# A change to a kernel

A Trainium2 kernel in Tile for eight cores. Each change is traced through the code before it is run; then its result is given, and at the end why.

## The inputs

From the reference program:

~~~python
D_MODEL = 1024
BATCH = 1
SEQ = 2048
DEPTH = 1
N_META = 16
D_MIX = D_MODEL
GLA_HEADS = 4
GLA_DK = D_MIX // 4 // GLA_HEADS
GLA_DV = D_MIX // 2 // GLA_HEADS
GLA_RANK = 16
GLA_TAU = 16.0
GLA_CHUNK = 64
GLA_PAD = GLA_CHUNK - N_META
SWA_HEADS = 8
SWA_KV_HEADS = 2
SWA_GROUP = SWA_HEADS // SWA_KV_HEADS
SWA_HD = D_MIX // 2 // SWA_HEADS
SWA_WINDOW = 128
SWA_BLOCK = 128
ROPE_DIM = SWA_HD // 4
ROPE_THETA = 500000.0
D_FF = 4 * D_MODEL
EPS = 1e-5
IN_SIZES = (GLA_HEADS * GLA_DK,
            GLA_HEADS * GLA_DK,
            GLA_HEADS * GLA_DV,
            GLA_HEADS * GLA_DV,
            GLA_RANK,
            SWA_HEADS * SWA_HD,
            SWA_KV_HEADS * SWA_HD,
            SWA_KV_HEADS * SWA_HD)
D_IN = sum(IN_SIZES)
kernel_name = "hybrid_gla_swa_sink_meta_layer"
_drawn_inputs = setup_float32
def setup_float32(seed: int = 0) -> dict:
    key = jax.random.key(0)
    ks = jax.random.split(key, 14)
    f32 = jnp.float32
    nrm = lambda k, shape, s: jax.random.normal(k, shape, f32) * s
    return {
        "x": nrm(ks[0], (BATCH, SEQ, D_MODEL), 1.0),
        "meta_tokens": nrm(ks[1], (N_META, D_MODEL), 1.0),
        "norm_mix_w": 1.0 + nrm(ks[2], (DEPTH, D_MODEL), 0.02),
        "w_in": nrm(ks[3], (DEPTH, D_MODEL, D_IN), D_MODEL ** -0.5),
        "w_gate_up": nrm(ks[4], (DEPTH, GLA_RANK, GLA_HEADS * GLA_DK), GLA_RANK ** -0.5),
        "b_gate": nrm(ks[5], (DEPTH, GLA_HEADS * GLA_DK), 0.1),
        "gla_norm_w": 1.0 + nrm(ks[6], (DEPTH, GLA_DV), 0.02),
        "sinks": nrm(ks[7], (DEPTH, SWA_HEADS), 1.0),
        "w_out": nrm(ks[8], (DEPTH, D_MIX, D_MODEL), D_MIX ** -0.5),
        "norm_ff_w": 1.0 + nrm(ks[9], (DEPTH, D_MODEL), 0.02),
        "w_ff1": nrm(ks[10], (DEPTH, D_MODEL, D_FF), D_MODEL ** -0.5),
        "w_ff2": nrm(ks[11], (DEPTH, D_FF, D_MODEL), D_FF ** -0.5),
        "final_norm_w": 1.0 + nrm(ks[12], (D_MODEL,), 0.02),
    }
def setup_float32(seed=0):
    import zlib
    import numpy as np
    out = dict(_drawn_inputs(seed))
    spreads = {}
    factors = {'norm_mix_w': 3.112,
     'b_gate': 2.82,
     'gla_norm_w': 6.356,
     'sinks': 64.0,
     'norm_ff_w': 10.108,
     'final_norm_w': 8.265}
    for name, (base, spread) in spreads.items():
        noise = np.random.default_rng([zlib.crc32(name.encode()), seed]).standard_normal(out[name].shape)
        drawn = base * np.exp(spread * noise) if base else spread * noise
        out[name] = __import__('jax').numpy.asarray(drawn.astype(out[name].dtype))
    for name, factor in factors.items():
        out[name] = (out[name] * factor).astype(out[name].dtype)
    return out
def setup_inputs():
    return {k: jnp.asarray(v).astype(jnp.bfloat16) for k, v in setup_float32(0).items()}
~~~

## The kernel

This version passes the check below.

~~~python
import numpy as np
import ml_dtypes
import concourse.bass as bass
import concourse.tile as tile
from concourse import mybir
from concourse.libnrt import PhysicalAddress, get_dma_mask_from_physical, logical_to_physical_core_id
F32 = mybir.dt.float32
BF = mybir.dt.bfloat16
U16 = mybir.dt.uint16
ACT = mybir.ActivationFunctionType
ALU = mybir.AluOpType
AX = mybir.AxisListType
EPS = 1e-5
NEG = -1e30
GROUPS = [list(range(8))]
def input_shard_spec():
    return {}
def _consts():
    P = 128
    ar = np.arange(P)
    ident = np.eye(P)
    rot = np.zeros((P, P))
    for h in range(2):
        for d in range(8):
            rot[h * 64 + d + 8, h * 64 + d] = -1.0
            rot[h * 64 + d, h * 64 + d + 8] = 1.0
    swap = np.roll(np.eye(P), 64, axis=1)
    rep = np.zeros((P, P))
    for h in range(8):
        for j in range(16):
            rep[j, h * 16 + j] = 1.0
    cmt = (ar[:, None] <= ar[None, :]).astype(float)
    tril = cmt.T.copy()
    vmm = np.zeros((P, 8))
    for h in range(8):
        vmm[h * 16:(h + 1) * 16, h] = 1.0
    parts = dict(cmt=cmt, rot=rot, swap=swap, rep=rep, tril=tril, vmm=vmm)
    offs, o = {}, 0
    for k, v in parts.items():
        offs[k] = (o, o + v.shape[1])
        o += v.shape[1]
    shared = np.concatenate(list(parts.values()), axis=1).astype(ml_dtypes.bfloat16)
    inv = 1.0 / (500000.0 ** (np.arange(0, 16, 2, dtype=np.float64) / 16))
    rope = np.zeros((8, P, 800))
    aux = np.zeros((8, P, 84), np.float32)
    for c in range(8):
        pos = np.concatenate([16 + 256 * c - 128 + np.arange(384), np.arange(16)]).astype(np.float64)
        ang = inv[:, None] * pos[None, :]
        cos = np.ones((64, 400))
        sin = np.zeros((64, 400))
        cos[:8] = cos[8:16] = np.cos(ang)
        sin[:8] = sin[8:16] = np.sin(ang)
        rope[c] = np.concatenate([np.tile(cos, (2, 1)), np.tile(sin, (2, 1))], axis=1)
        w = np.zeros((8, 8))
        for s in range(8):
            for t in range(s + 1, c):
                w[s, t] = 1.0
        w[7, :c] = 1.0
        msk = np.zeros(8)
        msk[:c] = 1.0
        msk[7] = 1.0
        aux[c, :, :64] = w.reshape(-1)
        aux[c, :, 72:80] = msk
        aux[c, :, 81] = NEG if c == 0 else 0.0
    return offs, ident.astype(ml_dtypes.bfloat16), shared, rope.astype(ml_dtypes.bfloat16), aux
def kernel(tc: tile.TileContext, ins: dict, outs: list) -> None:
    nc = tc.nc
    out = outs[0]
    offs, ident_np, shared_np, rope_np, aux_np = _consts()
    ident_d = nc.inline_tensor(ident_np, name="ident_tab")
    shared_d = nc.inline_tensor(shared_np, name="shared_tab")
    rope_d = nc.inline_tensor(rope_np, name="rope_tab")
    aux_d = nc.inline_tensor(aux_np, name="aux_tab")
    NSH = shared_np.shape[1]
    x2 = ins["x"][0]
    w_in = ins["w_in"][0].rearrange("(k p) c -> p k c", p=128)
    w_out = ins["w_out"][0].rearrange("(k p) c -> p k c", p=128)
    w1 = ins["w_ff1"][0].rearrange("(k p) c -> p k c", p=128)
    w2 = ins["w_ff2"][0].rearrange("(k p) c -> p k c", p=128)
    nc.scalar.preload_act_table_set("natural_log_exp_and_others")
    pid = nc.sync.partition_id()
    from contextlib import ExitStack
    with ExitStack() as es:
        cp = es.enter_context(tc.tile_pool(name="cp", bufs=1))
        wk = es.enter_context(tc.tile_pool(name="wk", bufs=2))
        ps = es.enter_context(tc.tile_pool(name="ps", bufs=4, space=bass.MemoryType.PSUM))
        php = es.enter_context(tc.tile_pool(name="ph", bufs=1))
        wp = es.enter_context(tc.tile_pool(name="wp", bufs=1))
        dr = es.enter_context(tc.tile_pool(name="dr", bufs=1, space=bass.MemoryType.DRAM))
        def T(shape, dt=BF, name="t"):
            return cp.tile(shape, dt, name=name)
        def PH(off, shape, dt=BF, name="ph"):
            return php.tile(shape, dt, name=name, offset=off)
        tags = dict(xn=("a2k", 3), fn=("a2k", 3), pts=("a2k", 3), sige=("a2k", 3), sq=("b2k", 2), hsq=("b2k", 2), ptc=("b2k", 2))
        tags["at"] = ("at", 2)
        for n_ in ("og", "qraw", "qt1", "qt2", "oswa", "kt1", "gsq"):
            tags[n_] = ("c1k", 4)
        def W(shape, dt=BF, name="w", bufs=2):
            tag, bufs = tags.get(name, (name, bufs))
            return wk.tile(shape, dt, name=name, tag=tag, bufs=bufs)
        nb = dict(acc=2, tr=2, f=2, o=2)
        def PA(shape=(128, 512), dt=F32, name="pa", tag="acc"):
            return ps.tile(list(shape), dt, name=name, tag=tag, bufs=nb[tag])
        def PT(shape, dt=BF, name="pt", tag="tr"):
            return ps.tile(list(shape), dt, name=name, tag=tag, bufs=nb[tag])
        def PO(shape=(128, 512), dt=F32, name="po"):
            return ps.tile(list(shape), dt, name=name, tag="o", bufs=2)
        V, S, PE, G = nc.vector, nc.scalar, nc.tensor, nc.gpsimd
        wz = T([128, 512], name="wz")
        V.memset(wz[:], 0.0)
        warm = PA(tag="o")
        for _ in range(13):
            PE.matmul(warm[:], lhsT=wz[:, 0:128], rhs=wz[:], start=True, stop=True)
        xo = T([128, 2, 1024], name="xo")
        xhm = PH(24576, [128, 2, 1024], name="xhm")
        for b in range(2):
            nc.sync.dma_start(out=xo[:, b, :], in_=x2[bass.ds(pid * 256 + b * 128, 128), :])
        nc.scalar.dma_start(out=xhm[0:16, 1, :], in_=ins["meta_tokens"][:, :])
        ident = T([128, 128], name="ident")
        nc.scalar.dma_start(out=ident[:], in_=ident_d[:, :])
        vec = T([32, 128], name="vec")
        vec2 = T([32, 128], name="vec2")
        wgu = T([128, 256], name="wgu")
        V.memset(vec[:], 0.0)
        V.memset(vec2[:], 0.0)
        V.memset(wgu[:], 0.0)
        nc.scalar.dma_start(out=vec[0:8, :], in_=ins["norm_mix_w"][0].rearrange("(k p) -> k p", p=128))
        nc.scalar.dma_start(out=vec[8:10, :], in_=ins["b_gate"][0].rearrange("(k p) -> k p", p=128))
        nc.scalar.dma_start(out=wgu[0:16, :], in_=ins["w_gate_up"][0])
        nc.gpsimd.dma_start(out=vec2[0:8, :], in_=ins["norm_ff_w"][0].rearrange("(k p) -> k p", p=128))
        nc.gpsimd.dma_start(out=vec2[8:9, :], in_=ins["gla_norm_w"][:, :])
        sh = T([128, NSH], name="sh")
        def C(k):
            a, b = offs[k]
            return sh[:, a:b]
        wg = {}
        sizes = dict(b=(1536, 2064), a=(0, 512), d=(512, 1024), c=(2064, 2320), e=(1024, 1536))
        held = []
        o = 0
        woff = {}
        for k, (lo, hi) in sizes.items():
            woff[k] = o
            o += 8 * (hi - lo) * 2
        hpid = (pid * 256 + 1920) % 2048
        rope = T([128, 800], name="rope")
        aux = T([128, 84], F32, name="aux")
        for k, (lo, hi) in sizes.items():
            wg[k] = wp.tile([128, 8, hi - lo], BF, name="win_" + k, offset=woff[k])
        snk = T([128, 8], name="snk")
        def load_w(k, a, b):
            return nc.sync.dma_start(out=wg[k][:, :, a:b], in_=w_in[:, :, sizes[k][0] + a:sizes[k][0] + b])
        load_w("b", 0, 128)
        load_w("a", 256, 512)
        nc.sync.dma_start(out=xhm[:, 0, :], in_=x2[bass.ds(hpid, 128), :])
        load_w("d", 0, 512)
        load_w("b", 128, 528)
        nc.sync.dma_start(out=aux[:], in_=aux_d[bass.ds(pid, 1)].rearrange("o p f -> (o p) f"))
        load_w("c", 0, 256)
        nc.sync.dma_start(out=rope[:], in_=rope_d[bass.ds(pid, 1)].rearrange("o p f -> (o p) f"))
        nc.sync.dma_start(out=sh[:], in_=shared_d[:, :])
        load_w("a", 0, 256)
        nc.sync.dma_start(out=snk[:], in_=ins["sinks"][0].partition_broadcast(128))
        held.append(load_w("e", 0, 512).ins)
        wo = wp.tile([128, 8, 1024], BF, name="wo", offset=69888)
        for i in range(2):
            d = nc.sync.dma_start(out=wo[:, :, i * 512:(i + 1) * 512], in_=w_out[:, :, i * 512:(i + 1) * 512])
            held.append(d.ins)
        fnw = T([128, 1024], name="fnw")
        w1t = []
        for i in range(8):
            t = wp.tile([128, 8, 512], BF, name=f"w1_{i}", offset=37120 + i * 8192 if i < 4 else (i - 4) * 8192)
            d = nc.sync.dma_start(out=t[:], in_=w1[:, :, i * 512:(i + 1) * 512])
            w1t.append(t)
            held.append(d.ins)
        held.append(nc.sync.dma_start(out=fnw[:], in_=ins["final_norm_w"][:].partition_broadcast(128)).ins)
        w2off = [86272, 90368, 32768] + [69888 + j * 4096 for j in range(4)] + [37120 + j * 4096 for j in range(8)] + [0]
        w2t = []
        for i in range(16):
            t = wp.tile([128, 2, 1024], BF, name=f"w2_{i}", offset=w2off[i])
            d = nc.sync.dma_start(out=t[:], in_=w2[:, 2 * i:2 * i + 2, :])
            held.append(d.ins)
            w2t.append(t)
        d0 = T([128, 2, 272], name="d0")
        G.memset(d0[:], 1.0)
        for c0 in (0, 128, 256):
            G.memset(d0[:, :, c0:c0 + 1], 0.0)
        bdm = T([128, 256], name="bdm")
        G.memset(bdm[:], 0.0)
        G.memset(bdm[0:64, 0:128], 1.0)
        G.memset(bdm[64:128, 128:256], 1.0)
        epst = T([128, 1], F32, name="epst")
        V.memset(epst[:], EPS)
        onet = T([128, 1], F32, name="onet")
        V.memset(onet[:], 1.0)
        vecT = [T([128, 32], F32, name=f"vecT{i}") for i in range(2)]
        nwc, bg = vecT[0][:, 0:8], vecT[0][:, 8:10]
        nfc, gnc = vecT[1][:, 0:8], vecT[1][:, 8:9]
        def cols():
            pv_ = PT([128, 2, 32])
            for i, v in enumerate((vec, vec2)):
                PE.transpose(pv_[:, i], v[:], ident[0:32, 0:32])
            for i in range(2):
                V.tensor_copy(out=vecT[i][:], in_=pv_[:, i])
            yield
        def keep_warm():
            while True:
                for _ in range(4):
                    PE.matmul(warm[:, 0:256], lhsT=wz[:, 0:128], rhs=wz[:, 0:256], start=True, stop=True)
                yield
        def rstd_of(ms, n, name, rows=128):
            l = W([128, n], F32, name=name + "l", bufs=4 if name == "rx" else 2)
            S.activation(out=l[0:rows], in_=ms, func=ACT.Ln, bias=epst[0:rows])
            r = W([128, n], F32, name=name + "r", bufs=4 if name == "rx" else 2)
            S.activation(out=r[0:rows], in_=l[0:rows], func=ACT.Exp, scale=-0.5)
            return r
        def transposed(dst, src, rows, col, tgs):
            cut = 5
            pt = [PT([128, cut, rows], tag=tgs[0]), PT([128, 8 - cut, rows], tag=tgs[1])]
            for k in range(8):
                PE.transpose(pt[k >= cut][:, k % cut, :], src[0:rows, k * 128:(k + 1) * 128], ident[0:rows, 0:rows])
            yield
            V.tensor_tensor(out=dst[:, 0:cut], in0=pt[0][:], in1=col[:, 0:cut, None].to_broadcast([128, cut, rows]), op=ALU.mult)
            for k in range(cut, 8):
                S.activation(out=dst[:, k], in_=pt[1][:, k - cut, :], func=ACT.Copy, scale=col[:, k:k + 1])
        uT = PH(0, [128, 8, 512], name="uT")
        G.memset(uT[:, :, 400:512], 0.0)
        def load_norm(s):
            rows = 16 if s == 3 else 128
            sq = W([128, 1024], BF, name="sq", bufs=2)
            ss = W([128, 1], F32, name="ss", bufs=4)
            xs = (xhm[:, 0], xo[:, 0], xo[:, 1], xhm[0:16, 1])[s]
            if s in (1, 3):
                S.activation(out=sq[0:rows], in_=xs, func=ACT.Square, scale=1 / 32, accum_out=ss[0:rows])
            else:
                V.scalar_tensor_tensor(out=sq[:], in0=xs, scalar=1 / 1024, in1=xs, op0=ALU.mult, op1=ALU.mult, accum_out=ss[:])
            yield
            r = rstd_of(ss[0:rows], 1, "rx", rows)
            yield
            xn = W([128, 1024], BF, name="xn")
            V.tensor_scalar(out=xn[0:rows], in0=xs, scalar1=r[0:rows], scalar2=None, op0=ALU.mult)
            dst = uT[:, :, s * 128:s * 128 + rows]
            yield from transposed(dst, xn, rows, nwc, (("f", "tr"), ("acc", "tr"), ("o", "f"), ("acc", "tr"))[s])
        def projT(w, c0, lo, hi, dst):
            for k in range(8):
                PE.matmul(dst, lhsT=w[:, k, c0:c0 + 128], rhs=uT[:, k, lo:hi], start=(k == 0), stop=(k == 7))
        def projN(w, c0, n, slot, dst):
            for k in range(8):
                PE.matmul(dst, lhsT=uT[:, k, slot * 128:(slot + 1) * 128], rhs=w[:, k, c0:c0 + n], start=(k == 0), stop=(k == 7))
        s16 = 1.0 / 16.0
        glr = T([128, 272], name="glr")
        zmin = PH(8192, [128, 2, 272], F32, name="zmin")
        zabs = PH(10368, [128, 2, 272], F32, name="zabs")
        B = T([128, 2, 272], F32, name="B")
        def gates_task():
            pl = PA([128, 272])
            projT(wg["b"], 0, 128, 400, pl[:])
            S.copy(out=glr[:], in_=pl[:])
            yield
            pz = [PA([128, 272], tag=("f", "o")[p]) for p in range(2)]
            for p in range(2):
                PE.matmul(pz[p][:], lhsT=wgu[:, p * 128:(p + 1) * 128], rhs=glr[:], start=True, stop=True)
                S.activation(out=zabs[:, p, :], in_=pz[p][:], func=ACT.Abs, bias=bg[:, p:p + 1])
            S.activation(out=zabs[:], in_=zabs[:], func=ACT.Exp, scale=-1.0)
            S.activation(out=zabs[:], in_=zabs[:], func=ACT.Ln, bias=onet[:])
            for p in range(2):
                V.tensor_scalar(out=zmin[:, p, :], in0=pz[p][:], scalar1=bg[:, p:p + 1], scalar2=0.0, op0=ALU.add, op1=ALU.min)
            yield
            V.tensor_tensor(out=zmin[:], in0=zmin[:], in1=zabs[:], op=ALU.subtract)
            V.tensor_tensor_scan(out=B[:].rearrange("p a b -> p (a b)"), data0=d0[:].rearrange("p a b -> p (a b)"), data1=zmin[:].rearrange("p a b -> p (a b)"), initial=0.0, op0=ALU.mult, op1=ALU.add)
        Bo = B[:, :, 0:256]
        B4 = Bo.rearrange("p a (g c) -> p a g c", c=64)
        B2 = Bo.rearrange("p a (g c) -> p a g c", c=128)
        kT = T([128, 2, 272], name="kT")
        vt = T([128, 3, 512], name="vt")
        def gk_task():
            for p in range(2):
                pk = PA([128, 272], tag=("acc", "f")[p])
                projT(wg["a"], 256 + p * 128, 128, 400, pk[:])
                yield
                V.tensor_copy(out=kT[:, p, :], in_=pk[:])
                yield
        def gv_task():
            for i, slot in enumerate((1, 2, 3)):
                pv = PA(tag=("o", "acc", "f")[i])
                projN(wg["d"], 0, 512, slot, pv[:])
                yield
                (V.tensor_copy if i == 1 else S.copy)(out=vt[:, i, :], in_=pv[:])
                yield
        cos, sin = rope[:, 0:400], rope[:, 400:800]
        kd = PH(34912, [128, 2, 384], name="kd")
        G.memset(kd[:, :, 272:384], 0.0)
        kbd = T([128, 2, 2, 400], name="kbd")
        G.memset(kbd[:], 0.0)
        qbd = PH(32864, [128, 2, 4, 2, 64], name="qbd")
        G.memset(qbd[:], 0.0)
        bend = T([128, 2, 3], F32, name="bend")
        Ed = PH(20992, [128, 2, 272], BF, name="Ed")
        ebl = T([128, 2, 2], F32, name="ebl")
        kdn = T([128, 6, 128], name="kdn")
        pay = T([128, 260], name="pay")
        S0c = T([128, 2, 256], name="S0c")
        Sm = T([128, 2, 128], name="Sm")
        gath = PH(28672, [128, 8, 260], name="gath")
        def states():
            V.tensor_scalar(out=bend[:, :, 0:2], in0=B2[:, :, :, 127], scalar1=s16, scalar2=None, op0=ALU.mult)
            V.tensor_scalar(out=bend[:, :, 2:3], in0=B[:, :, 271:272], scalar1=s16, scalar2=None, op0=ALU.mult)
            for p in range(2):
                for i, (lo, hi) in enumerate(((0, 128), (128, 256), (256, 272))):
                    S.activation(out=Ed[:, p, lo:hi], in_=B[:, p, lo:hi], func=ACT.Exp, scale=-s16, bias=bend[:, p, i:i + 1])
            S.activation(out=ebl[:], in_=bend[:, :, 0:2], func=ACT.Exp)
            yield
            ptk = PT([128, 6, 128])
            for p in range(2):
                V.tensor_tensor(out=kd[:, p, 0:272], in0=kT[:, p, :], in1=Ed[:, p, :], op=ALU.mult)
                for i in range(3):
                    PE.transpose(ptk[:, p * 3 + i, :], kd[:, p, i * 128:(i + 1) * 128], ident[:])
            yield
            gt32 = W([128, 2], F32, name="gt32")
            V.tensor_tensor(out=gt32[:], in0=B2[:, :, 0, 127], in1=B2[:, :, 1, 127], op=ALU.add)
            V.tensor_copy(out=pay[:, 256:258], in_=gt32[:])
            V.tensor_tensor(out=pay[:, 258:260], in0=gt32[:], in1=pay[:, 256:258], op=ALU.subtract)
            V.tensor_copy(out=kdn[:, 0:3], in_=ptk[:, 0:3])
            S.copy(out=kdn[:, 3:6], in_=ptk[:, 3:6])
            yield
            pS = [PA(), PA()]
            for i in (0, 1):
                for p in range(2):
                    PE.matmul(pS[i][:, p * 256:(p + 1) * 256], lhsT=kdn[:, p * 3 + i, :], rhs=vt[:, i, p * 256:(p + 1) * 256], start=True, stop=True)
            yield
            V.tensor_tensor(out=S0c[:], in0=pS[0][:].rearrange("p (a c) -> p a c", a=2), in1=bdm[:, None, :].to_broadcast([128, 2, 256]), op=ALU.mult)
            for h in range(2):
                r0, r1 = h * 64, h * 64 + 64
                for p in range(2):
                    last = V.scalar_tensor_tensor(
                        out=pay[r0:r1, p * 128:(p + 1) * 128],
                        in0=S0c[r0:r1, p, h * 128:(h + 1) * 128],
                        scalar=ebl[r0:r1, p, 1:2],
                        in1=pS[1][r0:r1, p * 256 + h * 128:p * 256 + (h + 1) * 128],
                        op0=ALU.mult,
                        op1=ALU.add,
                    )
            for d in held:
                tc.add_manual_dep(d, last.ins.name, mybir.DependencyInfo(mybir.DependencyClass.Sync, mybir.DependencyReason.DATA), reason="exchange first")
            yield
            with tc.collective(replica_groups=GROUPS, shared_outs=[gath[:]], sems=1) as cc:
                (recv,) = cc.sems
                inc = cc.remote_dma_broadcast_einops(gath[:], pay[:], remote_sem=recv, repeat="R p f -> S p R f")
                cc.wait_inc(recv, inc, acquire=[gath[:]])
            pm_ = PA()
            for p in range(2):
                PE.matmul(pm_[:, p * 256:(p + 1) * 256], lhsT=kdn[:, p * 3 + 2, :], rhs=vt[:, 2, p * 256:(p + 1) * 256], start=True, stop=True)
            for h in range(2):
                r0, r1 = h * 64, h * 64 + 64
                S.copy(out=Sm[r0:r1], in_=pm_[r0:r1, :].rearrange("p (a c) -> p a c", a=2)[:, :, h * 128:(h + 1) * 128])
        kraw = T([128, 400], name="kraw")
        kr = T([128, 400], name="kr")
        sv = T([128, 4, 128], name="sv")
        dv = T([128, 2, 128], name="dv")
        def swa_k():
            pk = PA([128, 400], tag="f")
            projT(wg["c"], 0, 0, 400, pk[:])
            S.copy(out=kraw[:], in_=pk[:])
            G.tensor_tensor(out=kr[:], in0=kraw[:], in1=cos, op=ALU.mult)
            yield
            prk = PA([128, 400], tag="f")
            PE.matmul(prk[:], lhsT=C("rot"), rhs=kraw[:], start=True, stop=True)
            t1 = W([128, 400], BF, name="kt1", bufs=1)
            V.tensor_tensor(out=t1[:], in0=prk[:], in1=sin, op=ALU.mult)
            V.tensor_tensor(out=kr[:], in0=kr[:], in1=t1[:], op=ALU.add)
            yield
            psw = PA([128, 400], tag="f")
            PE.matmul(psw[:], lhsT=C("swap"), rhs=kr[:], start=True, stop=True)
            for g in range(2):
                G.tensor_copy(out=kbd[g * 64:g * 64 + 64, g, g, :], in_=kr[g * 64:g * 64 + 64, :])
            S.copy(out=kbd[64:128, 0, 1, :], in_=psw[64:128, :])
            V.tensor_copy(out=kbd[0:64, 1, 0, :], in_=psw[0:64, :])
        def swa_v():
            pv = PA([128, 4, 128], tag="o")
            for s_ in range(4):
                projN(wg["c"], 128, 128, s_, pv[:, s_, :])
                if s_ == 1:
                    yield
            yield
            S.copy(out=sv[:], in_=pv[:])
            G.tensor_tensor(out=dv[:], in0=sv[:, 1:3, :], in1=sv[:, 0:2, :], op=ALU.subtract)
        qT = T([128, 2, 2, 128], name="qT")
        qr = T([128, 2, 4, 128], name="qr")
        def q_task(b):
            lo, hi = 128 + b * 128, 256 + b * 128
            pq = PA([128, 4, 128], tag=("f", "o")[b])
            for i in range(4):
                projT(wg["b"], 16 + i * 128, lo, hi, pq[:, i, :])
                if i == 1:
                    yield
            qraw = W([128, 4, 128], BF, name="qraw")
            S.activation(out=qraw[:], in_=pq[:], func=ACT.Copy, scale=0.125)
            yield
            pq2 = PA([128, 2, 128], tag="o")
            for p in range(2):
                projT(wg["a"], p * 128, lo, hi, pq2[:, p, :])
            yield
            S.activation(out=qT[:, b], in_=pq2[:], func=ACT.Copy, scale=0.125)
            yield
            prq = PA([128, 4, 128], tag=("f", "o")[b])
            PE.matmul(prq[:], lhsT=C("rot"), rhs=qraw[:], start=True, stop=True)
            t2 = W([128, 4, 128], BF, name="qt2")
            G.tensor_tensor(out=t2[:], in0=qraw[:], in1=cos[:, None, lo:hi].to_broadcast([128, 4, 128]), op=ALU.mult)
            yield
            t1 = W([128, 4, 128], BF, name="qt1")
            V.tensor_tensor(out=t1[:], in0=prq[:], in1=sin[:, None, lo:hi].to_broadcast([128, 4, 128]), op=ALU.mult)
            V.tensor_tensor(out=qr[:, b], in0=t1[:], in1=t2[:], op=ALU.add)
        vbd = T([128, 8, 64], name="vbd")
        def meta_v():
            vmm = C("vmm")
            pvm = PA([128, 128], tag="f")
            PE.matmul(pvm[:], lhsT=C("rep"), rhs=sv[:, 3, :], start=True, stop=True)
            for g in range(2):
                V.tensor_tensor(
                    out=vbd[:, g * 4:(g + 1) * 4, :],
                    in0=pvm[:, None, g * 64:(g + 1) * 64].to_broadcast([128, 4, 64]),
                    in1=vmm[:, g * 4:(g + 1) * 4, None].to_broadcast([128, 4, 64]),
                    op=ALU.mult,
                )
            yield
        Dm = PH(14720, [128, 2, 4, 64], F32, name="Dm")
        Eq = PH(18944, [128, 2, 4, 64], BF, name="Eq")
        Ek = PH(19968, [128, 2, 4, 64], BF, name="Ek")
        Eb = PH(22080, [128, 2, 256], BF, name="Eb")
        kk = T([128, 2, 2, 2, 64], name="kk")
        kk1 = T([128, 2, 2, 128], name="kk1")
        q2 = T([128, 2, 256], name="q2")
        cmt = C("cmt")
        ats = [None, None]
        def decays():
            V.tensor_tensor(out=Dm[:], in0=B4, in1=B4[:, :, :, 31:32].to_broadcast([128, 2, 4, 64]), op=ALU.subtract)
            cmd = W([128, 2, 2], F32, name="cmd")
            B22 = Bo.rearrange("p a (g i c) -> p a g i c", i=2, c=64)
            V.tensor_tensor(out=cmd[:], in0=B22[:, :, :, 1, 31], in1=B22[:, :, :, 0, 31], op=ALU.subtract)
            yield
            cm = T([128, 2, 2], F32, name="cm")
            S.activation(out=cm[:], in_=cmd[:], func=ACT.Exp, scale=s16)
            S.activation(out=Ek[:], in_=Dm[:], func=ACT.Exp, scale=-s16)
            S.activation(out=Eq[:], in_=Dm[:], func=ACT.Exp, scale=s16)
            S.activation(out=Eb[:], in_=Bo, func=ACT.Exp, scale=s16)
            yield
            kT4 = kT[:, :, 0:256].rearrange("p a (g c) -> p a g c", c=64)
            V.tensor_tensor(out=kk[:].rearrange("p a b h c -> p a (b h) c"), in0=kT4, in1=Ek[:], op=ALU.mult)
            for p in range(2):
                V.tensor_tensor(out=kk1[:, p, :, 0:64], in0=kk[:, p, :, 0, :], in1=cm[:, p, :, None].to_broadcast([128, 2, 64]), op=ALU.mult)
                G.tensor_copy(out=kk1[:, p, :, 64:128], in_=kk[:, p, :, 1, :])
        def intra(b):
            qTb = qT[:, b].rearrange("p a (g c) -> p a g c", c=64)
            for h in range(2):
                r0, r1 = h * 64, h * 64 + 64
                V.tensor_tensor(out=qbd[r0:r1, :, 2 * b:2 * b + 2, h, :], in0=qTb[r0:r1], in1=Eq[r0:r1, :, 2 * b:2 * b + 2], op=ALU.mult)
            V.tensor_tensor(out=q2[:, :, b * 128:(b + 1) * 128], in0=qT[:, b], in1=Eb[:, :, b * 128:(b + 1) * 128], op=ALU.mult)
            yield
            pa = PA([128, 4, 128], tag="o")
            for p in range(2):
                for i in range(2):
                    lhs = kk[:, p, b, :, :].rearrange("p h c -> p (h c)") if i == 0 else kk1[:, p, b, :]
                    PE.matmul(pa[:, 2 * p:2 * p + 2, i * 64:(i + 1) * 64], lhsT=lhs, rhs=qbd[:, p, b * 2 + i, :, :], start=True, stop=True)
            yield
            at = W([128, 4, 128], BF, name="at")
            ats[b] = at
            V.tensor_tensor(out=at[:], in0=pa[:], in1=cmt[:, None, :].to_broadcast([128, 4, 128]), op=ALU.mult)
        gates = [None, None]
        def out_gate(b):
            pr = PA(tag="f")
            projN(wg["e"], 0, 512, 1 + b, pr[:])
            yield
            e = W([128, 512], F32, name="sige")
            V.tensor_scalar(out=e[:], in0=pr[:], scalar1=-40.0, scalar2=None, op0=ALU.max)
            yield
            t = PH(24576 + b * 2048, [128, 512], F32, name=f"sigt{b}")
            S.activation(out=t[:], in_=e[:], func=ACT.Exp, scale=-1.0)
            S.activation(out=t[:], in_=t[:], func=ACT.Ln, bias=onet[:])
            S.activation(out=t[:], in_=t[:], func=ACT.Exp, scale=-1.0)
            gates[b] = gt = T([128, 4, 128], name=f"gate{b}")
            G.tensor_tensor(out=gt[:].rearrange("p h c -> p (h c)"), in0=e[:], in1=t[:], op=ALU.mult)
        tril = C("tril").bitcast(U16)
        oT = [T([128, 8, 128], name=f"oT{b}") for b in range(2)]
        def swa(b):
            den = W([128, 8], F32, name="den")
            ds = W([128, 8], F32, name="ds")
            pr = W([128, 8, 144], BF, name="prob")
            pts = W([128, 8, 128], BF, name="pts")
            ptc = W([128, 8, 128], BF, name="ptc")
            sc, pc, nm, ptp = [None] * 2, [None] * 2, [None] * 2, [None] * 2
            def scores(g):
                sc[g] = W([128, 4, 144], F32, name="sc", bufs=3)
                pm = PT([128, 4, 16], F32)
                pp = PA([128, 4, 128], tag="acc")
                pc[g] = PA([128, 4, 128], tag="acc")
                for i in range(2):
                    p = 2 * g + i
                    lq = qr[:, b, p, :]
                    PE.matmul(pp[:, 2 * i:2 * i + 2, :], lhsT=lq, rhs=kbd[:, g, :, b * 128:(b + 1) * 128], start=True, stop=True)
                    PE.matmul(pc[g][:, 2 * i:2 * i + 2, :], lhsT=lq, rhs=kbd[:, g, :, (b + 1) * 128:(b + 2) * 128], start=True, stop=True)
                    PE.matmul(pm[:, 2 * i:2 * i + 2, :], lhsT=lq, rhs=kbd[:, g, :, 384:400], start=True, stop=True)
                S.activation(out=sc[g][:, :, 0:128], in_=pp[:], func=ACT.Identity, bias=aux[:, 81 + b:82 + b])
                S.copy(out=sc[g][:, :, 128:144], in_=pm[:])
            def maxes(g):
                hs = slice(4 * g, 4 * g + 4)
                V.copy_predicated(out=sc[g][:, :, 0:128], mask=tril[:, None, :].to_broadcast([128, 4, 128]), data=pc[g][:])
                mx = W([128, 4], F32, name="mx")
                V.tensor_reduce(out=mx[:], in_=sc[g][:], axis=AX.X, op=ALU.max)
                V.tensor_tensor(out=mx[:], in0=mx[:], in1=snk[:, hs], op=ALU.max)
                nm[g] = W([128, 4], F32, name="nm")
                V.tensor_scalar(out=nm[g][:], in0=mx[:], scalar1=-1.0, scalar2=None, op0=ALU.mult)
                V.tensor_tensor(out=ds[:, hs], in0=snk[:, hs], in1=mx[:], op=ALU.subtract)
            def exps(g):
                ptp[g] = PT([128, 4, 128])
                for h in range(4):
                    S.activation(out=pr[:, 4 * g + h, :], in_=sc[g][:, h, :], func=ACT.Exp, bias=nm[g][:, h:h + 1], accum_out=den[:, 4 * g + h:4 * g + h + 1])
                    PE.transpose(ptp[g][:, h, :], pr[:, 4 * g + h, 0:128], ident[:])
            def probsT(g):
                hs = slice(4 * g, 4 * g + 4)
                S.copy(out=pts[:, hs], in_=ptp[g][:])
                V.tensor_tensor(out=ptc[:, hs], in0=ptp[g][:], in1=cmt[:, None, :].to_broadcast([128, 4, 128]), op=ALU.mult)
            scores(0)
            yield
            maxes(0)
            yield
            scores(1)
            yield
            maxes(1)
            yield
            exps(0)
            yield
            exps(1)
            prm = W([128, 8, 16], BF, name="prm")
            G.tensor_copy(out=prm[:], in_=pr[:, :, 128:144])
            S.activation(out=ds[:], in_=ds[:], func=ACT.Exp)
            yield
            probsT(0)
            yield
            probsT(1)
            V.tensor_tensor(out=den[:], in0=den[:], in1=ds[:], op=ALU.add)
            V.reciprocal(out=den[:], in_=den[:])
            ptm = PT([128, 128])
            PE.transpose(ptm[:], prm[:].rearrange("p h c -> p (h c)"), ident[:])
            pms = W([128, 128], BF, name="pms")
            S.copy(out=pms[:], in_=ptm[:])
            yield
            pov = PA([128, 8, 64])
            for h in range(8):
                g = h // 4
                PE.matmul(pov[:, h, :], lhsT=pts[:, h, :], rhs=sv[:, b, g * 64:(g + 1) * 64], start=(h == 0), stop=False, skip_group_check=True)
                PE.matmul(pov[:, h, :], lhsT=ptc[:, h, :], rhs=dv[:, b, g * 64:(g + 1) * 64], start=False, stop=False, skip_group_check=True)
            PE.matmul(pov[:], lhsT=pms[:], rhs=vbd[:], start=False, stop=True, skip_group_check=True)
            yield
            os_ = W([128, 8, 64], BF, name="oswa")
            V.tensor_tensor(out=os_[:], in0=pov[:], in1=den[:, :, None].to_broadcast([128, 8, 64]), op=ALU.mult)
            pto = PT([128, 4, 128])
            of = os_[:].rearrange("p h c -> p (h c)")
            for i in range(4):
                PE.transpose(pto[:, i, :], of[:, i * 128:(i + 1) * 128], ident[:])
            S.copy(out=oT[b][:, 4:8, :], in_=pto[:])
        Sin = T([128, 2, 256], name="Sin")
        Sb1 = T([128, 2, 256], name="Sb1")
        def incoming():
            Gs = W([128, 8, 2], F32, name="Gs")
            V.tensor_tensor(out=Gs[:], in0=gath[:, :, 256:258], in1=gath[:, :, 258:260], op=ALU.add)
            pw = W([128, 2, 8, 8], F32, name="pw", bufs=1)
            for p in range(2):
                V.tensor_tensor(
                    out=pw[:, p],
                    in0=aux[:, 0:64].rearrange("p (s t) -> p s t", t=8),
                    in1=Gs[:, :, p][:, None, :].to_broadcast([128, 8, 8]),
                    op=ALU.mult,
                )
            cf = T([128, 2, 8], F32, name="cf")
            V.tensor_reduce(out=cf[:], in_=pw[:], axis=AX.X, op=ALU.add)
            S.activation(out=cf[:], in_=cf[:], func=ACT.Exp, scale=s16)
            yield
            dg = T([128, 2, 8, 128], name="dg")
            G.tensor_tensor(out=cf[:], in0=cf[:], in1=aux[:, None, 72:80].to_broadcast([128, 2, 8]), op=ALU.mult)
            for p in range(2):
                (G, V)[p].tensor_tensor(
                    out=dg[:, p],
                    in0=ident[:, None, :].to_broadcast([128, 8, 128]),
                    in1=cf[:, p, 0:8, None].to_broadcast([128, 8, 128]),
                    op=ALU.mult,
                )
            psi = PA([128, 2, 128], tag="o")
            for p in (1, 0):
                for s_ in range(8):
                    PE.matmul(psi[:, p, :], lhsT=dg[:, p, s_, :], rhs=Sm[:, p, :] if s_ == 7 else gath[:, s_, p * 128:(p + 1) * 128], start=(s_ == 0), stop=(s_ == 7))
                yield
                V.tensor_tensor(
                    out=Sin[:, p, :].rearrange("q (h c) -> q h c", h=2),
                    in0=psi[:, p, None, :].to_broadcast([128, 2, 128]),
                    in1=bdm[:].rearrange("q (h c) -> q h c", h=2),
                    op=ALU.mult,
                )
                yield
            for p in range(2):
                V.scalar_tensor_tensor(out=Sb1[:, p, :], in0=Sin[:, p, :], scalar=ebl[:, p, 0:1], in1=S0c[:, p, :], op0=ALU.mult, op1=ALU.add)
        def gla(b):
            st = Sin if b == 0 else Sb1
            po = PA(tag="o")
            for h in range(4):
                PE.matmul(po[:, h * 128:(h + 1) * 128], lhsT=ats[b][:, h, :], rhs=vt[:, b, h * 128:(h + 1) * 128], start=(h == 0), stop=False, skip_group_check=True)
            for p in range(2):
                PE.matmul(po[:, p * 256:(p + 1) * 256], lhsT=q2[:, p, b * 128:(b + 1) * 128], rhs=st[:, p, :], start=False, stop=(p == 1), skip_group_check=True)
            yield
            ss = W([128, 4], F32, name="gss")
            for h in range(4):
                sq = W([128, 128], BF, name="gsq")
                S.activation(out=sq[:], in_=po[:, h * 128:(h + 1) * 128], func=ACT.Square, scale=128 ** -0.5, accum_out=ss[:, h:h + 1])
            r = rstd_of(ss[:], 4, "rg")
            yield
            og = W([128, 4, 128], BF, name="og")
            for h in range(4):
                V.scalar_tensor_tensor(out=og[:, h, :], in0=po[:, h * 128:(h + 1) * 128], scalar=r[:, h:h + 1], in1=gates[b][:, h, :], op0=ALU.mult, op1=ALU.mult)
            pto = PT([128, 4, 128])
            for i in range(4):
                PE.transpose(pto[:, i, :], og[:, i, :], ident[:])
            yield
            S.activation(out=oT[b][:, 0:4, :], in_=pto[:], func=ACT.Copy, scale=gnc)
        hres = [PH(28672 + b * 4096, [128, 1024], F32, name=f"hres{b}") for b in range(2)]
        fT = [PH(24576 + b * 2048, [128, 8, 128], name=f"fT{b}") for b in range(2)]
        def mix_out(b):
            ss = W([128, 2], F32, name="hss")
            ph = [PA(tag=("f", "acc")[b]) for _ in range(2)]
            def part(n, k0):
                for k in range(k0, k0 + 4):
                    PE.matmul(ph[n][:], lhsT=oT[b][:, k, :], rhs=wo[:, k, n * 512:(n + 1) * 512], start=(k == 0), stop=(k == 7))
            part(0, 0)
            part(1, 0)
            yield
            for n in range(2):
                part(n, 4)
                V.tensor_tensor(out=hres[b][:, n * 512:(n + 1) * 512], in0=ph[n][:], in1=xo[:, b, n * 512:(n + 1) * 512], op=ALU.add)
                sq = W([128, 512], BF, name="hsq")
                S.activation(out=sq[:], in_=hres[b][:, n * 512:(n + 1) * 512], func=ACT.Square, scale=1 / 32, accum_out=ss[:, n:n + 1])
            yield
            st = W([128, 1], F32, name="hst")
            V.tensor_tensor(out=st[:], in0=ss[:, 0:1], in1=ss[:, 1:2], op=ALU.add)
            r = rstd_of(st[:], 1, "rh")
            fn = W([128, 1024], BF, name="fn")
            for n in range(2):
                V.tensor_scalar(out=fn[:, n * 512:(n + 1) * 512], in0=hres[b][:, n * 512:(n + 1) * 512], scalar1=r[:], scalar2=None, op0=ALU.mult)
            yield from transposed(fT[b], fn, 128, nfc, ("tr", "tr"))
        tasks = dict(co=cols(), x0=load_norm(0), x1=load_norm(1), x2=load_norm(2), x3=load_norm(3), ga=gates_task(), gk=gk_task(), gv=gv_task(), st=states(), kv=swa_k(), sv=swa_v(), q0=q_task(0), q1=q_task(1), mv=meta_v(), de=decays(), i0=intra(0), i1=intra(1), g0=out_gate(0), g1=out_gate(1),
                     s0=swa(0), s1=swa(1), inc=incoming(), l0=gla(0), l1=gla(1), m0=mix_out(0), m1=mix_out(1))
        hT = [PH(b * 8192, [128, 32, 128], name=f"hT{b}") for b in range(2)]
        def ff1(b):
            for n4 in range(8):
                pf = PA([128, 4, 128], tag="f")
                for i in range(4):
                    for k in range(8):
                        PE.matmul(pf[:, i, :], lhsT=w1t[n4][:, k, i * 128:(i + 1) * 128], rhs=fT[b][:, k, :], start=(k == 0), stop=(k == 7))
                rl = PH(16384 + (n4 % 2) * 2048, [128, 4, 128], F32, name=f"rl{b}_{n4}")
                S.activation(out=rl[:], in_=pf[:], func=ACT.Relu)
                V.tensor_tensor(out=hT[b][:, n4 * 4:n4 * 4 + 4, :], in0=rl[:], in1=rl[:], op=ALU.mult)
                yield
        tasks["f0"] = ff1(0)
        tasks["f1"] = ff1(1)
        SCRIPT = """
            x3 x1 x2 x1 x1 co w x3 x2 x2 x1 x3 w x2 x3 w
            ga x0 x0 x0 ga gk x0 ga gk gk gk gv gv gv gv st q0 st st st q0 kv st gv gv st
            q0 q0 q0 kv sv q0 kv sv sv de de s0 mv de
            i0 s0 s0 i0 g0 s0 s0 i0 inc g0 s0 g0 s0 s0 g1 inc s0 inc inc inc l0 s0 inc s0 l0 l0 l0 g1 m0
            q1 q1 m0 q1 q1 g1 q1 m0 q1 i1
            m0 s1 s1 i1 f0 s1 i1 f0 s1 l1 f0 s1 l1 f0 s1 f0 s1 l1 f0 s1 l1 f0 s1 s1 f0 m1 m1 m1 m1
        """ + "f1 " * 8
        with tc.manual_schedule(engines={mybir.EngineType.PE, mybir.EngineType.Activation, mybir.EngineType.DVE}):
            warming = keep_warm()
            for name in SCRIPT.split():
                next(warming if name == "w" else tasks[name], None)
            for name, t_ in tasks.items():
                for _ in t_:
                    raise AssertionError(name)
        engs = [mybir.EngineType.Pool, mybir.EngineType.SP]
        rows = out[0].rearrange("(r s p) d -> r s p d", s=2, p=128)
        rv = [wp.tile([128, 7, 1024], BF, name=f"rv{b}", offset=4096 + b * 14336) for b in range(2)]
        with tc.collective(replica_groups=GROUPS, shared_outs=[rv[0][:], rv[1][:]], sems=8) as cc:
            for b in range(2):
                y = PH(20480 + b * 2048, [128, 1024], name=f"y{b}")
                if b == 0:
                    cuts = ((0, 512), (512, 1024))
                    yps = [PA(tag="o") for _ in cuts]
                    order = [(n, k) for k in range(32) for n in range(2)]
                else:
                    cuts = ((0, 512), (512, 768), (768, 1024))
                    yps = [PA(tag=t) for t in ("acc", "f", "acc")]
                    order = [(n, k) for n in range(3) for k in range(32)]
                for n, k in order:
                    lo, hi = cuts[n]
                    PE.matmul(yps[n][:, 0:hi - lo], lhsT=hT[b][:, k, :], rhs=w2t[k // 2][:, k % 2, lo:hi], start=(k == 0), stop=(k == 31))
                ss = W([128, 4], F32, name="yss")
                for n, (lo, hi) in enumerate(cuts):
                    V.tensor_tensor(out=hres[b][:, lo:hi], in0=yps[n][:, 0:hi - lo], in1=hres[b][:, lo:hi], op=ALU.add)
                    sq = W([128, 512], BF, name="hsq")
                    S.activation(out=sq[:, 0:hi - lo], in_=hres[b][:, lo:hi], func=ACT.Square, scale=1 / 32, accum_out=ss[:, n:n + 1])
                    V.tensor_tensor(out=hres[b][:, lo:hi], in0=hres[b][:, lo:hi], in1=fnw[:, lo:hi], op=ALU.mult)
                    if n:
                        V.tensor_tensor(out=ss[:, n:n + 1], in0=ss[:, n - 1:n], in1=ss[:, n:n + 1], op=ALU.add)
                r = rstd_of(ss[:, len(cuts) - 1:len(cuts)], 1, "rh")
                V.tensor_scalar(out=y[:, 0:640], in0=hres[b][:, 0:640], scalar1=r[:], scalar2=None, op0=ALU.mult)
                S.activation(out=y[:, 640:1024], in_=hres[b][:, 640:1024], func=ACT.Copy, scale=r[:])
                for arm in tc.SwitchCoreId(engs):
                    me, lg0 = arm.logical % 8, arm.logical - arm.logical % 8
                    phys = lambda lg: logical_to_physical_core_id(lg, arm.node_id_4, trn_type="TRN2")
                    sem = lambda q: cc.sems[7] if b == 0 else cc.sems[q - 1]
                    mask = lambda q: get_dma_mask_from_physical(phys(lg0 + q), phys(lg0))
                    if me == 0:
                        cc.wait_entry_barrier(synchronizes=[rv[b][:]])
                        nc.sync.dma_start(out=rows[0, b], in_=y[:])
                        if b == 0:
                            cc.wait_inc(sem(0), sum(mask(q).bit_count() for q in range(1, 8)), acquire=[rv[b][:]])
                            nc.sync.dma_start(out=rows[1:8, b].rearrange("r p d -> p r d"), in_=rv[b][:])
                        else:
                            for q in (1, 2, 4, 6, 5, 3, 7):
                                cc.wait_inc(sem(q), mask(q).bit_count(), acquire=[rv[b][:, q - 1, :]])
                                nc.sync.dma_start(out=rows[q, b], in_=rv[b][:, q - 1, :])
                    else:
                        dst = phys(lg0)
                        pa = PhysicalAddress.from_phys(dst, node_id=arm.node_id_4)
                        cc.remote_dma(
                            rv[b][:, me - 1, :],
                            y[:],
                            remote_sem=sem(me),
                            pid=pa.pnc,
                            routing_id=pa.rid,
                            dma_engine_mask=mask(me),
                        )
~~~

## The check

Each version is built for the chip and then run in the instruction-level simulator with its race detector on. The run must end, and the outputs must be finite and agree with the reference within bounds. A version can fail by a data race, a semaphore race, a deadlock, NaN or inf, wrong values, a read of memory that it has not written, or a refusal by the build. The simulator fills memory that was never written with NaN and refuses most reads of bytes that still belong to an earlier tile. Tile gives a tile its slot at its first write; tiles of one tag take their slots in the order in which the code first writes them, while other ready work may be reordered; a deadlock over slots is found when the kernel is built. The race detector takes semaphore waits and drains, with what follows from them, as order. Queue order serves between TensorE's matmuls and transposes, except in the row-tile case below; on another engine it does not order a compute instruction's write after an earlier compute instruction's read, whatever the distance. It also counts as data races, when nothing orders them, two engines on one PSUM bank and 32-partition quadrant, reads included; two matmuls from different row tiles of one tiling mode into one bank and quadrant; and two Pool instructions in which different Q7 cores both read or both write the same 16 partitions, the cores being counted from each operand's start partition. A wait on an engine's compute instruction covers its earlier compute instructions. Most reads of SBUF or PSUM bytes last written under another tensor's name are refused, padding included.

## Change 1, to the kernel above

~~~diff
--- before.py
+++ after.py
@@ -238,6 +238,7 @@
             yield
             xn = W([128, 1024], BF, name="xn")
             V.tensor_scalar(out=xn[0:rows], in0=xs, scalar1=r[0:rows], scalar2=None, op0=ALU.mult)
+            yield
             dst = uT[:, :, s * 128:s * 128 + rows]
             yield from transposed(dst, xn, rows, nwc, (("f", "tr"), ("acc", "tr"), ("o", "f"), ("acc", "tr"))[s])
         def projT(w, c0, lo, hi, dst):
@@ -346,6 +347,7 @@
                 (recv,) = cc.sems
                 inc = cc.remote_dma_broadcast_einops(gath[:], pay[:], remote_sem=recv, repeat="R p f -> S p R f")
                 cc.wait_inc(recv, inc, acquire=[gath[:]])
+            yield
             pm_ = PA()
             for p in range(2):
                 PE.matmul(pm_[:, p * 256:(p + 1) * 256], lhsT=kdn[:, p * 3 + 2, :], rhs=vt[:, 2, p * 256:(p + 1) * 256], start=True, stop=True)
@@ -360,7 +362,7 @@
             pk = PA([128, 400], tag="f")
             projT(wg["c"], 0, 0, 400, pk[:])
             S.copy(out=kraw[:], in_=pk[:])
-            G.tensor_tensor(out=kr[:], in0=kraw[:], in1=cos, op=ALU.mult)
+            V.tensor_tensor(out=kr[:], in0=kraw[:], in1=cos, op=ALU.mult)
             yield
             prk = PA([128, 400], tag="f")
             PE.matmul(prk[:], lhsT=C("rot"), rhs=kraw[:], start=True, stop=True)
@@ -371,7 +373,7 @@
             psw = PA([128, 400], tag="f")
             PE.matmul(psw[:], lhsT=C("swap"), rhs=kr[:], start=True, stop=True)
             for g in range(2):
-                G.tensor_copy(out=kbd[g * 64:g * 64 + 64, g, g, :], in_=kr[g * 64:g * 64 + 64, :])
+                (V, G)[g].tensor_copy(out=kbd[g * 64:g * 64 + 64, g, g, :], in_=kr[g * 64:g * 64 + 64, :])
             S.copy(out=kbd[64:128, 0, 1, :], in_=psw[64:128, :])
             V.tensor_copy(out=kbd[0:64, 1, 0, :], in_=psw[0:64, :])
         def swa_v():
@@ -404,7 +406,7 @@
             prq = PA([128, 4, 128], tag=("f", "o")[b])
             PE.matmul(prq[:], lhsT=C("rot"), rhs=qraw[:], start=True, stop=True)
             t2 = W([128, 4, 128], BF, name="qt2")
-            G.tensor_tensor(out=t2[:], in0=qraw[:], in1=cos[:, None, lo:hi].to_broadcast([128, 4, 128]), op=ALU.mult)
+            (V, G)[b].tensor_tensor(out=t2[:], in0=qraw[:], in1=cos[:, None, lo:hi].to_broadcast([128, 4, 128]), op=ALU.mult)
             yield
             t1 = W([128, 4, 128], BF, name="qt1")
             V.tensor_tensor(out=t1[:], in0=prq[:], in1=sin[:, None, lo:hi].to_broadcast([128, 4, 128]), op=ALU.mult)
@@ -441,6 +443,7 @@
             S.activation(out=cm[:], in_=cmd[:], func=ACT.Exp, scale=s16)
             S.activation(out=Ek[:], in_=Dm[:], func=ACT.Exp, scale=-s16)
             S.activation(out=Eq[:], in_=Dm[:], func=ACT.Exp, scale=s16)
+            yield
             S.activation(out=Eb[:], in_=Bo, func=ACT.Exp, scale=s16)
             yield
             kT4 = kT[:, :, 0:256].rearrange("p a (g c) -> p a g c", c=64)
@@ -453,6 +456,7 @@
             for h in range(2):
                 r0, r1 = h * 64, h * 64 + 64
                 V.tensor_tensor(out=qbd[r0:r1, :, 2 * b:2 * b + 2, h, :], in0=qTb[r0:r1], in1=Eq[r0:r1, :, 2 * b:2 * b + 2], op=ALU.mult)
+            yield
             V.tensor_tensor(out=q2[:, :, b * 128:(b + 1) * 128], in0=qT[:, b], in1=Eb[:, :, b * 128:(b + 1) * 128], op=ALU.mult)
             yield
             pa = PA([128, 4, 128], tag="o")
@@ -626,12 +630,12 @@
             ph = [PA(tag=("f", "acc")[b]) for _ in range(2)]
             def part(n, k0):
                 for k in range(k0, k0 + 4):
-                    PE.matmul(ph[n][:], lhsT=oT[b][:, k, :], rhs=wo[:, k, n * 512:(n + 1) * 512], start=(k == 0), stop=(k == 7))
-            part(0, 0)
-            part(1, 0)
+                    PE.matmul(ph[n][:], lhsT=oT[b][:, k, :], rhs=wo[:, k, n * 512:(n + 1) * 512], start=(k == 4), stop=(k == 3))
+            part(0, 4)
+            part(1, 4)
             yield
             for n in range(2):
-                part(n, 4)
+                part(n, 0)
                 V.tensor_tensor(out=hres[b][:, n * 512:(n + 1) * 512], in0=ph[n][:], in1=xo[:, b, n * 512:(n + 1) * 512], op=ALU.add)
                 sq = W([128, 512], BF, name="hsq")
                 S.activation(out=sq[:], in_=hres[b][:, n * 512:(n + 1) * 512], func=ACT.Square, scale=1 / 32, accum_out=ss[:, n:n + 1])
@@ -659,12 +663,11 @@
         tasks["f0"] = ff1(0)
         tasks["f1"] = ff1(1)
         SCRIPT = """
-            x3 x1 x2 x1 x1 co w x3 x2 x2 x1 x3 w x2 x3 w
-            ga x0 x0 x0 ga gk x0 ga gk gk gk gv gv gv gv st q0 st st st q0 kv st gv gv st
-            q0 q0 q0 kv sv q0 kv sv sv de de s0 mv de
-            i0 s0 s0 i0 g0 s0 s0 i0 inc g0 s0 g0 s0 s0 g1 inc s0 inc inc inc l0 s0 inc s0 l0 l0 l0 g1 m0
-            q1 q1 m0 q1 q1 g1 q1 m0 q1 i1
-            m0 s1 s1 i1 f0 s1 i1 f0 s1 l1 f0 s1 l1 f0 s1 f0 s1 l1 f0 s1 l1 f0 s1 s1 f0 m1 m1 m1 m1
+            x3 x1 x2 co x1 x1 x1 x2 x2 x3 x3 x2 x3 w x1 w x2 x3 w
+            ga x0 x0 x0 ga x0 gk x0 ga gk gk gk gv st gv gv q0 st gv st st kv st
+            st q0 de kv q0 de q0 q0 kv q0 s0 i0 s0 s0 de de i0 i0 g0 s0 sv sv inc s0 sv g0 i0
+            g0 s0 gv gv st inc mv inc s0 q1 inc inc s0 inc l0 s0 l0 l0 s0 l0 inc m0 q1 q1 q1 m0 g1 g1 m0 q1 q1 i1
+            m0 s1 s1 i1 i1 f0 s1 i1 f0 s1 l1 f0 s1 l1 f0 g1 s1 f0 s1 l1 f0 s1 l1 f0 s1 s1 f0 m1 m1 m1 m1
         """ + "f1 " * 8
         with tc.manual_schedule(engines={mybir.EngineType.PE, mybir.EngineType.Activation, mybir.EngineType.DVE}):
             warming = keep_warm()
~~~

### Trace

1. Hunks in order.
 - `load_norm`: a `yield` after the `xn` write, so 5 steps instead of 4.
 - `states`: a `yield` after the collective, so 7 steps; `pm_` (tag acc) and `Sm` move to step 7.
 - `swa_k`: the `kr` product goes G to V; the `kbd` copy for g=0 goes to V.
 - `q_task`: `t2` (tag c1k) goes to V for b=0.
 - `decays`: a `yield` before `Eb`, 4 steps. `intra`: a `yield` before `q2`, 4 steps.
 - `mix_out`: k 4..7 first, then 0..3, with start/stop moved.
 - `SCRIPT`: new order, touching all PSUM tags (acc, tr, f, o, two banks each), W tags and the PH offsets.

2. Does every generator finish? Token counts: x0..x3 5 each; co 1; ga 3; gk 4; gv 6; st 7; kv 3; sv 3; q0 1+5=6; q1 1+3+2=6; de 4; i0 4; i1 4; g0 3; g1 3; s0 10; s1 10; inc 7 for 6 steps, where `next(..., None)` absorbs the extra; mv 1; l0, l1, m0, m1 4 each; f0 8; f1 8. `gk`, `gv`, `co` and `mv` have only a bare end left, and `raise AssertionError(name)` is not reached.

3. Line 1: x3(1) x1(1) x2(1) co x1(2,3,4) x2(2,3) x3(2,3) x2(4) x3(4) w x1(5) w x2(5) x3(5) w. tr: `pv_`, x1, x3; the third reuses the bank of `pv_`, already copied in co. acc: x1, x3. o: `warm`, x2. f: x2. `nwc` is written in co before x1(5). The tag a2k has three `xn` tiles, matching 3 slots.

4. Line 2. ga(1) puts `pl` in acc after x1(5) read the old tile; uT columns 128:400 exist after x1(5), x2(5), x3(5). ga(2) takes f, and o on the `warm` bank after the last w. x0(4) takes f (x2's, evacuated) and tr (x1's, evacuated). gk(1) takes acc after x3(5). ga(3) writes `B` before st(1) reads it. gk(3) takes f after `pz[0]` was read in ga(2). gv(1) o, gv(3) acc, gv(4) writes `vt[:, 1]`. st(2) reads `kT`, complete after gk(4). st(4) takes both acc banks: gk's tile was read in gk(2), gv's in gv(4). It reads `vt` 0 and 1, both written. kv(1) takes f after gk(4) and needs all of uT, complete after x0(5).

5. Could the moved `kr` product on V close a cycle with the held DMAs? kv(1) is before st(5), whose `last` releases `held`. The V product reads `rope`, whose load is not in `held`; the same holds for `sh` and `snk`. The first PE reads of `wg["e"]` and `wo` come at g0(1) and m0(1), after st(5). No cycle.

6. f: kv's `pk` is read in kv(1), q0's `pq` in q0(2), then `prk` in kv(2), so `prk`, `prq` and `psw` each find a bank already read. The o bank for `pq2` was `pz[1]`'s. `t2` on V has both inputs in SBUF starting at partition 0, both multiplied elementwise; legal, and its same-engine consumer gets a semaphore from the scheduler.

7. `(V, G)[g].tensor_copy` writes kbd[0:64,0,0] on V and kbd[64:128,1,1] on G, disjoint from each other and from the S and V copies of `psw` in quadrants 2-3 and 0-1. Is the Pool copy starting at partition 64 a core conflict? It writes bytes that `G.memset(kbd[:], 0.0)` wrote from other cores, but that is a tracked write-after-write on the same tile. The Trainium skill (GPSIMD Engine Reference) says such a pair needs a wait on the producer's semaphore; tracked overlap supplies it. The V copy waits for the memset as a cross-engine dependency. `kr` now has a V writer and only one Pool reader.

8. Rest of line 3: s0(1) i0(1) s0(2) s0(3) de(3) de(4) i0(2) i0(3) g0(1) s0(4) sv(1) sv(2) inc(1) s0(5) sv(3) g0(2) i0(4). s0(1) uses both acc banks; both `pS` were read in st(5). It needs `qr` from q0(6) and `kbd` from kv(3). s0(3) reuses them after maxes(0). i0(1) reads `Eq` from de(2) and `qT` from q0(4). i0(2) reads `Eb` from de(3). i0(3) reads `kk`, `kk1` from de(4), in the o bank of gv(1). sv(1) takes the bank of `pq2`, read in q0(4). inc(1) reads `gath` after the collective at st(6); its sender reads only `pay`, done at st(5), so the data it sends does not make the cores wait in a ring.

9. Line 4: g0(3) s0(6) gv(5) gv(6) st(7) inc(2) mv inc(3) s0(7) q1(1) inc(4) inc(5) s0(8) inc(6) l0(1) s0(9) l0(2) l0(3) s0(10) l0(4) inc m0(1) q1(2,3,4) m0(2) g1(1) g1(2) m0(3) q1(5) q1(6) i1(1). Is `Sm` written before inc(2) multiplies by it? gv(6) writes `vt[:, 2]`, st(7) writes `Sm`, then inc(2): yes. `pm_` takes acc after `pp` was read in s0(3).

10. Tag o is tightest here. `psi` takes the bank of `pa`, read in i0(4). q1(1)'s `pq` takes the bank of `pv`, read in sv(3), and stays live until q1(2). l0(1) needs the other, free after inc(5) read `psi`. q1(3) follows q1(2). Never three live. Tag f: mv takes g0's bank after g0(2); m0(1) takes two banks after gv(6) and mv; g1(1) comes after m0(2) read them. Tag tr: ptm after s0(7), `pto` of l0 after s0(8), `pto` of s0 on ptm's bank; m0(3) takes two after l0(4) and s0(10).

11. `mix_out`: part(n,4) runs k=4 with start=True, 5, 6, 7 without; part(n,0) runs 0..3 with stop at k=3. ph[0] and ph[1] are separate banks, so the second start clears nothing of the first. As the Trainium skill (PSUM) states, only the first matmul there may carry the clearing flag, and k=4 is issued first. Both oT halves exist: s0(10) and l0(4) precede m0(1); s1(10) and l1(4) precede m1(1).

12. Line 5: m0(4) s1(1,2) i1(2,3) f0(1) s1(3) i1(4) f0(2) s1(4) l1(1) f0(3) s1(5) l1(2) f0(4) g1(3) s1(6) f0(5) s1(7) l1(3) f0(6) s1(8) l1(4) f0(7) s1(9,10) f0(8) m1. `gates[1]` is set in g1(3), before l1(3). tr: ptp0, ptp1, then l1's pto after s1(7) freed ptp0, then ptm after probsT(1) freed ptp1, then s1's pto after l1(4). o: `pa` until i1(4), `po` l1(1) to l1(3). f0(1) takes f after g1(2).

13. Fixed offsets. hT0 (0..8192) overlays `uT`: its last reader is q1(3) or g1(1), before f0(1). The odd `rl` (18432..20480) overlays Eq and Ek: last `Eq` read i1(1), before f0(2). `rl` 16384 overlays the tail of `Dm`, read in de. hres0 (28672..32768) overlays `gath`, last read inc(4), before m0(2). hres1 overlays `qbd`, read in i1(3), before m1. fT0 overlays sigt0, finished at g0(3), before m0(4); sigt1 finishes at g1(3), before m1(4). sigt0 follows the last `xhm` read. w1_4..w1_7 overlay win tiles whose last PE reads, q1(3) and g1(1), precede f0(5).

14. W tags: c1k holds at most qraw1, qt2, qt1 plus one of four; a2k holds sige1 from g1(2) to g1(3) beside `fn`, then pts1, within three. No stall cycle.

15. Nothing failed. The riskiest new point is the tag-o bank held by q1(1) across l0(1); it closes because inc(5) reads `psi` first and q1(2) precedes q1(3). The second is `Sm`, closed by st(7) before inc(2). The forecast is a pass, with leftover risk in the collective's Pool ordering.

Verdict before the run: it passes the check (chance of passing: 90 in 100).

### Result

The version passed the check.

## Why change 1 passed

A near version read memory that it had not written, or went out of bounds:

~~~text
concourse.bass_interp.WorkerFailure: Worker process crashed during simulation: 1 (exit code 1), 2 (exit code 1), 3 (exit code 1), 4 (exit code 1), 5 (exit code 1), 6 (exit code 1), 7 (exit code 1), 8 (exit code 1)
Worker 1 raised RuntimeError: Attempt to read data for sbuf tensor Eb_269 (id: 82) accessed memory that's uninitialized
(The other workers' errors are in this exception's `raised`, and on stderr.)
~~~

From that version to this one:

~~~diff
--- before.py
+++ after.py
@@ -457,4 +457,5 @@
                 r0, r1 = h * 64, h * 64 + 64
                 V.tensor_tensor(out=qbd[r0:r1, :, 2 * b:2 * b + 2, h, :], in0=qTb[r0:r1], in1=Eq[r0:r1, :, 2 * b:2 * b + 2], op=ALU.mult)
+            yield
             V.tensor_tensor(out=q2[:, :, b * 128:(b + 1) * 128], in0=qT[:, b], in1=Eb[:, :, b * 128:(b + 1) * 128], op=ALU.mult)
             yield
@@ -665,7 +666,7 @@
             x3 x1 x2 co x1 x1 x1 x2 x2 x3 x3 x2 x3 w x1 w x2 x3 w
             ga x0 x0 x0 ga x0 gk x0 ga gk gk gk gv st gv gv q0 st gv st st kv st
-            st q0 de kv q0 de q0 q0 kv q0 s0 i0 s0 s0 de de i0 g0 s0 sv sv inc s0 sv g0 i0
-            g0 s0 gv gv inc mv st inc s0 q1 inc inc s0 inc l0 s0 l0 l0 s0 l0 inc m0 q1 q1 q1 m0 g1 g1 m0 q1 q1 i1
-            m0 s1 s1 i1 f0 s1 i1 f0 s1 l1 f0 s1 l1 f0 g1 s1 f0 s1 l1 f0 s1 l1 f0 s1 s1 f0 m1 m1 m1 m1
+            st q0 de kv q0 de q0 q0 kv q0 s0 i0 s0 s0 de de i0 i0 g0 s0 sv sv inc s0 sv g0 i0
+            g0 s0 gv gv st inc mv inc s0 q1 inc inc s0 inc l0 s0 l0 l0 s0 l0 inc m0 q1 q1 q1 m0 g1 g1 m0 q1 q1 i1
+            m0 s1 s1 i1 i1 f0 s1 i1 f0 s1 l1 f0 s1 l1 f0 g1 s1 f0 s1 l1 f0 s1 l1 f0 s1 s1 f0 m1 m1 m1 m1
         """ + "f1 " * 8
         with tc.manual_schedule(engines={mybir.EngineType.PE, mybir.EngineType.Activation, mybir.EngineType.DVE}):
~~~

The easiest place to break is the order of the exponentials in `decays` against their readers in `intra`. In both versions `Eb` is written by `S.activation(out=Eb[:], in_=Bo, func=ACT.Exp, scale=s16)` in the third `de` step. The script runs the first `i0` before that step.

In the near version the `q2` product, which reads `Eb`, belonged to that first `i0`, so it was issued before any write of `Eb`. The message names exactly that tensor: `Eb_269`, uninitialized. The added `yield` moves the product to the second `i0`. The script now has `de de i0 i0`, so that step follows `de` steps three and four. The first `i0` keeps only the `qbd` products, which read `Eq` from the second `de`.

The second hunk also closes a like fault, which the message does not name. In the near version `inc mv st inc` put the second `inc` before the seventh `st`, so the matmul on `Sm[:, p, :]` preceded the `S.copy` that writes `Sm`. Here `st inc mv inc` reverses them.

The rule comes from the message and the stated check: memory must be written before it is read. In these hand-ordered streams the code's own order decides that. The `mix_out` swap is sound because `k == 4` carries `start` and is issued first in each bank.

The trace in hindsight. The forecast was right. Step 8 decided it: "i0(2) reads `Eb` from de(3)", the read that broke in the near version. Step 9 closes the like case of `Sm`, st(7) before inc(2). The trace's token, bank and offset counts recount correctly.

One part of step 7 is false. It says of two Pool writes that the skill "says such a pair needs a wait on the producer's semaphore"; the GPSIMD page states this for a Pool instruction that reads what another core wrote. The order there rests on tracked write-after-write.

Step 15 names the tag-o bank as riskiest and leaves out `Eb`. The pass settles its doubt about the collective's Pool ordering for the simulator only; on a chip, not run.

To carry over. When a hand-written step script is reordered and `yield` lines are added, recount for each moved read which step of the producing generator writes the tile, and check that this step stands earlier in the script.
